# A change to a kernel

A Trainium2 kernel in raw Bass. Each change is traced through the code before it is run; then its result is given, and at the end why.

## The inputs

From the reference program:

~~~python
D_MODEL = 1024
BATCH = 1
SEQ = 256
DEPTH = 2
D_POOL = D_MODEL // 2
POOL_WINDOWS = (2, 4, 8, 16)
N_POOL_GROUPS = len(POOL_WINDOWS)
POOL_GROUP = D_POOL // N_POOL_GROUPS
D_ATTN = D_MODEL // 2
HEAD_DIM = 64
N_HEADS = D_ATTN // HEAD_DIM
DILATED_PATTERNS = ((128, 1), (512, 4), (2048, 16))
Q_BLOCK = 128
D_IN = D_POOL + 3 * D_ATTN
D_FF = 2816
N_EXPERTS = 8
TOP_K = 2
D_FF_EXPERT = 3584
EPS = 1e-6
N_DENSE = (DEPTH + 1) // 2
N_MOE = DEPTH // 2
D_MIX = D_MODEL
N_HEADS_A = 4
N_HEADS_B = 4
N_HEADS_C = D_MIX // HEAD_DIM - N_HEADS_A - N_HEADS_B
ROPE_DIM = HEAD_DIM // 4
ROPE_THETA = 500000.0
MOBA_BLOCK = 256
MOBA_TOPK = 3
DSA_TOPK = 256
IDX_HEADS = 8
IDX_DIM = 64
N_MOD = 9
RMS_EPS = 1e-6
NEG = -1e30
D_IN_2 = sum(SPLIT_SIZES)
_drawn_inputs = setup_inputs
def setup_inputs(seed=0):
    out = dict(first_inputs(seed))
    for name, value in second_inputs(seed + 1).items():
        if name != "x":
            out[name + "_2"] = value
    return out
def setup_inputs(seed=0):
    import zlib
    import numpy as np
    out = dict(_drawn_inputs(seed))
    spreads = {}
    factors = {'b_ada_2': 2.671, 'norm_g_2': 2.771, 'qk_g_2': 8.0, 'out_g_2': 4.263}
    for name, (base, spread) in spreads.items():
        noise = np.random.default_rng([zlib.crc32(name.encode()), seed]).standard_normal(out[name].shape)
        drawn = base * np.exp(spread * noise) if base else spread * noise
        out[name] = __import__('jax').numpy.asarray(drawn.astype(out[name].dtype))
    for name, factor in factors.items():
        out[name] = (out[name] * factor).astype(out[name].dtype)
    return out
~~~

## The kernel

This version passes the check below. Parts that the changes do not touch are left out, as marked.

~~~python
from contextlib import ExitStack
import concourse.bass as bass
import numpy as np
from concourse import mybir
P = 128
T = 256
D = 1024
KB = D // P
TT = T // P
D_FF = 2816
D_FFX = 3584
NE = 8
IDX = 8
NS = 4
TILE = 3072
FB = TILE // KB // P
# ... lines 17 to 37 left out
OUTP = -(-KB // FB)
FF = D_FF // P
FX = D_FFX // P
# ... lines 41 to 44 left out
STREAM = [IN1, OUTP, FF, IN1, OUTP, NE * FX] + [FF, IN2, OUTP, FF] * 2
STARTS = [sum(STREAM[:i]) for i in range(len(STREAM) + 1)]
N_TILES = STARTS[-1]
IN_STAGE = (0, 3, 7, 11)
FFN_STAGE = (2, 5, 6, 9, 10, 13)
MOE_STAGE = 5
HEADS = {0: 0, 1: 2, 2: 3, 5: 6, 6: 7, 7: 9, 8: 10, 9: 11, 10: 13}
HEAD_AT = {n: i for i, n in enumerate(HEADS)}
SECOND_AT = {n: i for i, n in enumerate(n for n in HEADS if HEADS[n] in FFN_STAGE)}
CAT_ORDER = (0, 1, 2, 3, 4, 5, 6, 7), (4, 5, 6, 7, 0, 1, 2, 3)
CAT_FIRST = 4, 6
# ... lines 56 to 59 left out
SPLITS = [STARTS[i] - (STREAM[MOE_STAGE] if i > MOE_STAGE else 0) for i in range(len(STREAM) + 1)]
# ... lines 61 to 79 left out
def build(nc, x_in, wstream, astream, crow, wpool, wrouter, vectors, consts, out):
# ... lines 81 to 86 left out
    with ctx:
        def sb(name, shape, dtype=fp32):
            return ctx.enter_context(nc.sbuf_tensor(name, shape, dtype))
        def sem(name):
            return ctx.enter_context(nc.semaphore(name))
        w_parts = sb("w_parts", [P, 2, 2, TILE], fp32r)
        w_hi, w_lo = w_parts[:, 0], w_parts[:, 1]
        ring = sb("ring", [P, NS, TILE])
# ... lines 95 to 142 left out
        slot_out = nc.dram_tensor("slot_out", (NE * CAP, D), fp32).ap()
        mod = sb("mod", [P, 2, MODB])
        mod_all = mod[:, :, :].rearrange("p l b -> p (l b)")
        gs = sb("gs", [P, 6, KB])
        qkg = sb("qkg", [P, 8])
        both = sb("both", [P, 3 * KB + 1])
        hg = sb("hg", [P, 6, KB])
        ones = sb("ones", [P, P])
        cst = sb("cst", [P, N_CONST])
        vec = sb("vec", [P, N_VEC])
        wp = proj[:, 16:20, :].rearrange("p (g h) (i f) -> p (g h i) f", g=4, i=2)
        wr = sb("wr", [P, KB, NE])
        def C(name):
            a, w = CONST[name]
            return cst[:, a:a + w]
        def V(name, i=0, n=None):
            a, w = VEC[name]
            return vec[:, a + i:a + i + (n or 1)]
        ps = ctx.enter_context(nc.psum_tensor("ps", [P, 8, 512], fp32))
# ... lines 162 to 167 stand in the diff
        split_used = sem("split_used")
        ah_ready = sem("ah_ready")
        as_ready = sem("as_ready")
        ada_in = [sem(f"ada_in{s}") for s in range(ADA_SLOTS)]
        ada_used = sem("ada_used")
        crow_in = sem("crow_in")
        silu_row_ready = sem("silu_row_ready")
        x_loaded = sem("x_loaded")
        consts_loaded = sem("consts_loaded")
        stored = sem("stored")
        const_set = sem("const_set")
        x_ready = sem("x_ready")
        sq_ready = sem("sq_ready")
        ss_ready = sem("ss_ready")
        both_squares = sem("both_squares")
        both_roots = sem("both_roots")
        final_sq = sem("final_sq")
        final_ss = sem("final_ss")
        final_root = sem("final_root")
# ... lines 187 to 246 left out
        xup_lo = sem("xup_lo")
# ... lines 248 to 302 left out
        def moe_tile(n):
            return (STARTS[MOE_STAGE] + n) % NS, 16 * ((STARTS[MOE_STAGE] + n) // NS + 1)
# ... lines 305 to 308 left out
        UP = 2 * KB * P
# ... lines 310 to 318 left out
        def up_part(c):
            return 2 * c - 1 if c else 0
# ... lines 321 to 337 left out
        def tile_half(stage, i, h):
            w = 2 * D if stage in IN_STAGE[:2] and i >= IN1_F else TILE
# ... lines 340 to 344 left out
        def unit_tile(m, u):
            i, _, _, last = UNITS[m // 2][u]
            return SPLITS[IN_STAGE[m]] + i, last
# ... lines 348 to 363 left out
        def head_part(n, half):
            if HEADS[n] in FFN_STAGE:
                return slice(half * D, (half + 1) * D)
            cut = UP if n else TILE // 2
            return slice(half * cut, cut + half * (TILE - cut))
        def norm_at(n):
            return n - (n > 4)
        def head_half(n, k):
            if HEADS[n] not in FFN_STAGE and n:
                return {0: 0, UP // COLS: 1}.get(k)
            return {0: 0, KB // 2: 1}.get(k)
        Y_COUNT = {}
        done = 0
        for stage in Y_STAGE:
            if stage == MOE_STAGE:
                continue
            for k in range(KB):
                last = k == KB - 1 or (stage not in FFN_STAGE and k % FB == FB - 1)
                done += not last
                Y_COUNT[stage, k] = (last, SPLITS[stage + 1] if stage in FFN_STAGE
                                     else SPLITS[stage] + k // FB + 1) if last else (last, done)
# ... lines 385 to 409 stand in the diff
            sp.wait_ge(stored, 32)
        @block.gpsimd
        def _(pool):
            nc.gpsimd.memset(ones[:, :], 1.0).then_inc(const_set, 1)
            nc.gpsimd.memset(win[0][:, :, 0:16], 0.0).then_inc(const_set, 1)
            nc.gpsimd.memset(win[1][:, :, 0:16], 0.0).then_inc(const_set, 1)
            nc.gpsimd.memset(upad[:, :, 0:16], 0.0).then_inc(const_set, 1)
            pool.wait_ge(const_set, 4)
            def row():
                pool.dma_start(silu_row, crow).then_inc(crow_in, 16)
            def norm(n):
                for i in range(3):
                    pool.wait_ge(sq_ready, KB * norm_at(n) + 2 * i + 2)
                    nc.gpsimd.tensor_tensor(sq[:, 2 * i, :], sq[:, 2 * i, :], sq[:, 2 * i + 1, :], ALU.add)\
                        .then_inc(pair_ready, 1)
            def ada_first(g):
                at = g * ADA_PER
                for i in range(ADA_SLOTS):
                    if at:
                        pool.wait_ge(ada_used, at)
                    pool.dma_start(ada_w[:, i, :], astream[at + i]).then_inc(ada_in[i], 16)
            def ada_rest(g):
                at = g * ADA_PER
                with nc.gpsimd.Fori(1, ADA_PER // ADA_SLOTS) as r:
                    for i in range(ADA_SLOTS):
                        pool.wait_ge(ada_used, r * ADA_SLOTS + (at + i - ADA_SLOTS + 1))
                        pool.dma_start(ada_w[:, i, :], astream[bass.ds(r * ADA_SLOTS + (at + i), 1), :, :]
                                       .rearrange("a p n -> p (a n)")).then_inc(ada_in[i], 16)
            def windows(m):
# ... lines 439 to 452 left out
                nc.gpsimd.tensor_tensor(sq[:, 0:4, :], sq[:, 0:4, :], upad[:, :, 16:16 + T],
                                        ALU.subtract).then_inc(d_ready, 1)
# ... lines 455 to 482 left out
            def token_rows():
# ... lines 484 to 486 left out
                for j in range(2):
                    for tt in range(TT):
                        nc.gpsimd.indirect_dma_start(
                            slot_rows[:, :], bass.IndirectOffsetOnAxis(ap=slot_of[:, j, tt:tt + 1], axis=0),
# ... lines 491 to 493 left out
                for tt in range(TT):
                    for j in range(2):
                        nc.gpsimd.indirect_dma_start(
                            ytok[:, tt, j, :], None, slot_out[:, :],
                            bass.IndirectOffsetOnAxis(ap=slot_of[:, j, tt:tt + 1], axis=0)).then_inc(rows_back, 16)
# ... lines 499 to 518 left out
            ropes(2)
            sticks(2)
            pool.wait_ge(as_ready, KB * (SPLIT_INPUTS.index("c2") + 1))
            row()
            ada_first(2)
            norm(7)
            ada_rest(2)
            ada_first(3)
            norm(8)
            ada_rest(3)
            norm(9)
            ropes(3)
            sticks(3)
            norm(10)
        @block.scalar
        def _(act):
            nc.scalar.preload_act_table_set("natural_log_exp_and_others")
            act.wait_ge(x_loaded, 16 * 2)
            act.wait_ge(const_set, 4)
            def head(n, half, unused=True):
# ... lines 539 to 544 stand in the diff
                    .then_inc(head_hi, 1)
            def inverse_root(dst, log, squares, eps, scale=1.0):
                after(act, "act", nc.scalar.activation(log, squares, ACT.Ln, scale=scale, bias=eps))
                return nc.scalar.activation(dst, log, ACT.Exp, scale=-0.5)
            def norm(n):
                early = n in NORM_AFTER.values()
                if n in (2, 5, 6, 8, 9):
                    nc.scalar.preload_act_table_set("natural_log_exp_and_others")
                if n in HEADS and n and not early:
                    head(n, 0)
                    head(n, 1)
                if n == 5:
                    act.wait_ge(both_roots, 1)
                for k in range(KB):
                    if n:
                        act.wait_ge(x_ready, KB * (n - 1 - (n == 5)) + k + 1)
                    nc.scalar.activation(sq[:, k, :], xT[:, k, :], ACT.Square,
                                         scale=both[:, KB + k:KB + k + 1] if n == 5 else D ** -0.5)\
                        .then_inc(sq_ready, 1)
                if early and HEADS[n] not in FFN_STAGE:
# ... lines 565 to 577 left out
                if n in HEADS:
                    if n == 0:
                        head(n, 1)
                    act.sem_inc(hi_ready, 1 if HEADS[n] in FFN_STAGE else 2)
                if n < 3:
                    split_input(f"n{n}", hT, h_ready, KB * n)
                elif n >= 5:
# ... lines 585 to 589 left out
                                    3 * ((n - 5) % 3) * KB + k + 1]
                        nc.scalar.activation(a_hi[:, k, :], sq[:, k, :], ACT.Identity, bias=shift)\
                            .then_inc(ah_ready, 1)
                        if n == 5:
                            nc.scalar.activation(hT[:, k, :], xT[:, k, :], ACT.Square).then_inc(final_sq, 1)
                if n in HEADS:
                    stage = HEADS[n]
                    if stage in FFN_STAGE:
                        second(n, 1).then_inc(hi_ready, 1)
                    else:
                        hi_tile(stage, 1)
            def second(n, half):
                stage, at = HEADS[n], slice(half * D, (half + 1) * D)
                r, q = (STARTS[stage] + 1) % NS, (SPLITS[stage] + 1) % 2
                act.wait_ge(split_used, SPLITS[stage])
                act.wait_ge(tile_in[r], 16 * ((STARTS[stage] + 1) // NS + 1))
                return nc.scalar.activation(w_hi[:, q, at], ring[:, r, at], ACT.Copy)
            def split_input(name, src, ready, before):
                for k in range(KB):
                    act.wait_ge(ready, before + k + 1)
# ... lines 610 to 615 stand in the diff
            def hi_tile(stage, i):
                if i < STREAM[stage]:
                    for h in range(2):
                        hi_half(stage, i, h)
            def hi_half(stage, i, h):
                q = SPLITS[stage] + i
                if q >= 2:
                    act.wait_ge(split_used, q - 1)
                hi(stage, i, *tile_half(stage, i, h))
            def hi_outproj(stage):
                for i in range(2, OUTP):
                    hi_tile(stage, i)
            def in_copies(m, first=0, end=None):
                stage = IN_STAGE[m]
                for n, (i, kind, at, last) in list(enumerate(UNITS[m // 2]))[first:end]:
                    bank = unit_bank(m, n)
                    wait_unit(act, m, n)
                    if kind == "v":
                        cols, (v, tt) = IN_COLS[m // 2], at
                        a, b = sum(cols[:v]), sum(cols[:v + 1])
# ... lines 636 to 645 left out
                    if last:
                        if i + 2 < STREAM[stage]:
                            hi_tile(stage, i + 2)
                        elif m >= 2 and i + 2 == STREAM[stage]:
# ... lines 650 to 818 left out
                        cat_hi(m, range(4))
                softmax_units(m, between)
                cat_norm(m)
            def copy_sticks(m, pair):
                act.wait_ge(co_ready, 8 * (m - 2) + 2 * pair + 2)
                nc.scalar.activation(cat[:, 4 + pair, :], ps[:, 4 + pair % 2, 0:T], ACT.Copy)\
                    .then_inc(co_copied, 1)
            def ffn(f, n):
                base, stage = chunks_before(f), FFN_STAGE[f]
                q0, i0 = SPLITS[stage], STARTS[stage]
                def chunk(c, r=0, last=False):
                    s, nx = (i0 + c) % NS, (i0 + c + 1) % NS
                    rt_ = 16 // NS
                    if c and not last:
                        act.wait_ge(gu_ready, r + (base + c))
                        act.wait_ge(tile_in[nx], r * rt_ + 16 * ((i0 + c + 1) // NS + 1))
                        nc.scalar.activation(w_hi[:, (q0 + c + 1) % 2, 0:UP], ring[:, nx, 0:UP], ACT.Copy)\
                            .then_inc(hi_ready, 1)
                    if last and f in NORM_AFTER:
                        act.wait_ge(gu_ready, base + c)
# ... lines 839 to 845 stand in the diff
                    if base + c >= 2:
                        act.wait_ge(hid_ready, r + (base + c - 1))
                    gu = ps[:, gu_bank(c):gu_bank(c) + 2, :]
                    nc.scalar.activation(sm[:, c % 2::2, :], gu[:, :, T:2 * T], ACT.Copy).then_inc(gu_copied, 1)
                    if f == 2 and c == 0:
                        act.wait_ge(final_ss, 1)
                        inverse_root(norm_s[:, 0, :], norm_s[:, 0, :], ps[:, FINAL_BANK, 0:T], V("eps"), 1.0 / D)\
                            .then_inc(final_root, 1)
                    act.wait_ge(gu_added, r + (base + c + 1))
                    nc.scalar.activation(sg[:, c % 2, :], sg[:, c % 2, :], ACT.Silu).then_inc(sg_ready, 1)
                lead, rounds = ffn_loop(n)
                for c in range(lead):
                    chunk(c)
                    if c == 0 and f in (0, 2, 3):
                        act.wait_ge(crow_in, 16 * ((0, 2, 3).index(f) + 1))
                        nc.scalar.activation(silu_row, silu_row, ACT.Silu).then_inc(silu_row_ready, 1)
                for c in range(lead, n - 1):
                    chunk(c)
                chunk(n - 1, last=True)
            def up_hi_half(n, r, half):
                s, n_in = moe_tile(n)
                act.wait_ge(tile_in[s], r * (16 * FX // NS) + n_in)
                nc.scalar.activation(up_hi[:, n % 2, half * D:(half + 1) * D], ring[:, s, half * D:(half + 1) * D],
# ... lines 869 to 875 stand in the diff
                for n in range(2):
                    for half in range(2):
                        up_hi_half(n, 0, half)
            def moe_wide():
                for _ in range(PIECES * (NE - 1)):
                    act.sem_inc(ye_out, 16)
                with nc.scalar.Fori(0, NE) as e, nc.scalar.Fori(0, FX // NS) as r:
                    for j in range(NS):
                        c = e * FX + r * NS + j
                        act.wait_ge(gu_wide, c + 1)
                        act.wait_ge(hid_wide, c + 1)
                        nc.scalar.activation(sg[:, j % 2, :], ps[:, 4 + j % 2, 0:T], ACT.Silu)\
                            .then_inc(sg_wide, 1)
            def tokens(n_e, r, half, bank):
                act.wait_ge(xg_ready, r * 2 + (2 * n_e + half + 1))
                nc.scalar.activation(he_hi[:, n_e % 2, 4 * half:4 * half + 4, 0:CAP],
                                     ps[:, bank, 0:4 * CAP].rearrange("p (k c) -> p k c", k=4), ACT.Copy)\
                    .then_inc(xg_hi, 1)
            def moe_fast():
# ... lines 895 to 981 left out
        def _(dve):
            dve.wait_ge(x_loaded, 16 * 2)
            dve.wait_ge(const_set, 4)
            def head(n, half):
                at = head_part(n, half)
                r, q = STARTS[HEADS[n]] % NS, SPLITS[HEADS[n]] % 2
                dve.wait_ge(head_hi, 2 * HEAD_AT[n] + half + 1)
                nc.vector.tensor_tensor(w_lo[:, q, at], ring[:, r, at], w_hi[:, q, at], ALU.subtract)\
                    .then_inc(head_lo, 1)
            def norm(n):
# ... lines 992 to 994 left out
                elif n < 3:
# ... lines 996 to 1001 left out
                if n in SECOND_AT:
                    stage = HEADS[n]
                    dve.wait_ge(second_hi, SECOND_AT[n] + 1)
                    q = (SPLITS[stage] + 1) % 2
                    nc.vector.tensor_tensor(w_lo[:, q, 0:D], ring[:, (STARTS[stage] + 1) % NS, 0:D],
                                            w_hi[:, q, 0:D], ALU.subtract).then_inc(second_lo, 1)
# ... lines 1008 to 1019 left out
                def rest(k):
                    dve.wait_ge(ah_ready, KB * e + k + 1)
                    if n >= 5:
                        dve.wait_ge(normed, KB * (n - 5) + k + 1)
                        at = s_at(k)
                        nc.vector.scalar_tensor_tensor(
                            a_lo[:, k, :], sq[:, k, :], mod[:, (n - 5) // 3, at:at + 1], a_hi[:, k, :],
                            ALU.add, ALU.subtract).then_inc(as_ready, 1)
                    else:
                        dve.wait_ge(h_ready, KB * n + k + 1)
                        nc.vector.tensor_tensor(a_lo[:, k, :], hT[:, k, :], a_hi[:, k, :],
                                                ALU.subtract).then_inc(as_ready, 1)
# ... lines 1032 to 1042 left out
                if n in HEADS:
                    stage = HEADS[n]
                    dve.wait_ge(head_lo, 2 * HEAD_AT[n] + 2)
                    if stage in FFN_STAGE:
                        dve.sem_inc(split_ready, 1)
                        lo(stage, 1, D, UP, 2 * SPLITS[stage] + 1, False)
                    else:
                        dve.sem_inc(split_ready, 2)
                        dve.sem_inc(tile_used, 1)
                        lo_tiles(stage, [1])
            def lo(stage, i, a, b, n, free):
                dve.wait_ge(hi_ready, n + 1)
                q = (SPLITS[stage] + i) % 2
                nc.vector.tensor_tensor(w_lo[:, q, a:b], ring[:, (STARTS[stage] + i) % NS, a:b],
                                        w_hi[:, q, a:b], ALU.subtract).then_inc(split_ready, 1)
                if free:
                    dve.wait_ge(split_ready, n + 1)
                    dve.sem_inc(tile_used, 1)
            def lo_tiles(stage, tiles):
                for i in tiles:
                    for h in range(2):
                        lo(stage, i, *tile_half(stage, i, h), 2 * (SPLITS[stage] + i) + h, h == 1)
# ... lines 1065 to 1114 left out
            def cat_rest(m, p):
# ... lines 1116 to 1118 left out
                nc.vector.tensor_tensor(a_lo[:, k, :], cat[:, k, :], a_hi[:, k, :],
                                        ALU.subtract).then_inc(as_ready, 1)
            def cat_norm(m):
                first = CAT_FIRST[m // 2]
                if m >= 2:
                    for p in range(first):
                        cat_scaled(m, p)
                    for p in range(first):
# ... lines 1127 to 1129 left out
                cat_scaled(m, first)
                for p in range(first + 1, KB):
# ... lines 1132 to 1135 left out
            def lo_outproj(m, j, h):
                stage = IN_STAGE[m] + 1
                lo(stage, j, h * TILE // 2, (h + 1) * TILE // 2, 2 * (SPLITS[stage] + j) + h, h == 1)
            def mixer1(m):
                u, stage = 4 * m, IN_STAGE[m]
                first = CAT_FIRST[0]
# ... lines 1142 to 1155 left out
                for p in range(first):
# ... lines 1157 to 1159 left out
                for p in range(first):
# ... lines 1161 to 1164 left out
            def mixer2(m):
                l = m - 2
                tiles = STREAM[IN_STAGE[m]]
# ... lines 1168 to 1234 left out
                def softplus(h):
# ... lines 1236 to 1243 left out
                    nc.vector.tensor_tensor(st_d[:, n % 2, 1, :], st_d[:, n % 2, 0, :], z,
                                            ALU.subtract).then_inc(sp_ready, 1)
# ... lines 1246 to 1270 left out
            def ffn(f, n):
                base, stage = chunks_before(f), FFN_STAGE[f]
                q0, i0 = SPLITS[stage], STARTS[stage]
                def ada_block(i, n_in, at):
                    dve.wait_ge(ada_in[i % ADA_SLOTS], n_in + 16 * (i // ADA_SLOTS + 1))
# ... lines 1276 to 1278 left out
                def chunk(c, r=0, last=False, blocks=()):
                    b = c % 2
                    if c and not last:
                        n_part = 2 * q0 + up_part(c + 1)
                        dve.wait_ge(hi_ready, r * 2 + (n_part + 1))
                        nc.vector.tensor_tensor(w_lo[:, (q0 + c + 1) % 2, 0:UP],
                                                ring[:, (i0 + c + 1) % NS, 0:UP],
                                                w_hi[:, (q0 + c + 1) % 2, 0:UP], ALU.subtract)\
                            .then_inc(split_ready, 1)
                    if last and f in NORM_AFTER:
                        for half in range(2 if HEADS[NORM_AFTER[f]] in FFN_STAGE else 1):
# ... lines 1290 to 1292 left out
                    nc.vector.tensor_tensor(w_lo[:, (q0 + c) % 2, UP:TILE], ring[:, (i0 + c) % NS, UP:TILE],
                                            w_hi[:, (q0 + c) % 2, UP:TILE], ALU.subtract)\
                        .then_inc(split_ready, 1)
                    dve.wait_ge(split_ready, r * 2 + (n_part + 1))
                    dve.sem_inc(tile_used, 1)
# ... lines 1298 to 1312 left out
                    nc.vector.tensor_tensor(hid_lo[:, b, :], hid[:, b, :], hid_hi[:, b, :], ALU.subtract)\
                        .then_inc(hid_ready, 1)
                lead, rounds = ffn_loop(n)
                if f in ADA_FFN:
                    b0 = ADA_FFN.index(f) * ADA_PER
                    assert lead - 1 + 2 * NS * rounds == ADA_PER and 2 * NS % ADA_SLOTS == 0
# ... lines 1319 to 1327 left out
                        final_scaled(c - FINAL_AT - 1)
                chunk(n - 1, last=True)
                if f in ADA_FFN:
                    modulation(ADA_FFN.index(f))
            def both_norms():
                g = V("final", 0, KB)
                after(dve, "dve", nc.vector.tensor_tensor(both[:, 0:KB], g, g, ALU.mult))
                nc.vector.tensor_scalar(both[:, 0:KB], both[:, 0:KB], EPS, 1.0 / D, ALU.add, ALU.mult)\
                    .then_inc(both_squares, 1)
                after(dve, "dve", nc.vector.tensor_tensor(both[:, 2 * KB:3 * KB], gs[:, 0, :], g, ALU.mult))
                after(dve, "dve", nc.vector.tensor_scalar(both[:, 3 * KB:3 * KB + 1], V("eps"), EPS, None, ALU.mult))
            def final_scaled(i):
                if i == 1:
                    dve.wait_ge(final_root, 1)
                if 1 <= i <= KB // 2:
                    for k in (2 * i - 2, 2 * i - 1):
                        nc.vector.scalar_tensor_tensor(xT[:, k, :], xT[:, k, :], V("final", k), norm_s[:, 0, :],
                                                       ALU.mult, ALU.mult).then_inc(x_ready, 1)
            def up_lo_half(n, r, half):
                s, _ = moe_tile(n)
# ... lines 1348 to 1354 stand in the diff
                nc.vector.tensor_tensor(wd_lo[:, n % 2, :], ring[:, s, UP:TILE], wd_hi[:, n % 2, :],
                                        ALU.subtract).then_inc(signal, 1)
            def moe_wide():
                slots()
                gates()
                dve.sem_inc(hid_wide, 2)
                dve.sem_inc(y_added, 1)
                with nc.vector.Fori(0, NE) as e:
                    nc.vector.tensor_tensor(
                        diag.rearrange("p (t c) -> p t c", t=TT),
                        C("ident").unsqueeze(1).broadcast_to([P, TT, P]),
                        rt[:, 3, :, bass.ds(e, 1)].broadcast_to([P, TT, P]), ALU.mult).then_inc(diag_wide, 1)
                    dve.wait_ge(gate_wide, e + 1)
                    nc.vector.tensor_copy(gate, ps[:, 6, 0:T]).then_inc(gate_copied, 1)
                    with nc.vector.Fori(0, FX // NS) as r:
                        for j in range(NS):
                            c, b = e * FX + r * NS + j, j % 2
                            dve.wait_ge(sg_wide, c + 1)
                            dve.wait_ge(tile_used, c + (STARTS[MOE_STAGE] - 1))
# ... lines 1374 to 1379 stand in the diff
                                .then_inc(hid_wide, 1)
                    dve.wait_ge(tile_used, e * FX + (STARTS[MOE_STAGE] + FX))
                    for b in range(4):
                        x2 = xT[:, 2 * b:2 * b + 2, :]
                        if b == 0:
                            dve.wait_ge(y_added, e * 4 + 1)
                        nc.vector.tensor_tensor(x2, x2, ps[:, b, :].rearrange("p (h t) -> p h t", h=2),
                                                ALU.add).then_inc(y_added, 1)
                dve.wait_ge(y_added, 4 * NE + 1)
                dve.sem_inc(x_ready, KB)
            def tokens(n_e, r, half, bank):
                dve.wait_ge(xg_hi, r * 2 + (2 * n_e + half + 1))
                at = slice(4 * half, 4 * half + 4)
                nc.vector.tensor_tensor(he_lo[:, n_e % 2, at, 0:CAP],
                                        ps[:, bank, 0:4 * CAP].rearrange("p (k c) -> p k c", k=4),
# ... lines 1395 to 1400 stand in the diff
                                            rt[:, 3, tt, e:e + 1], ALU.is_equal, ALU.mult).then_inc(gplace_ready, 1)
                def mix(tt, j):
                    if j == 0:
                        dve.wait_ge(rows_back, 16 * 4)
                        nc.vector.tensor_scalar(ytok[:, tt, 0, :], ytok[:, tt, 0, :], rt[:, 9, tt, 0:1], None,
                                                ALU.mult).then_inc(scaled_row, 1)
                    else:
                        dve.wait_ge(scaled_row, tt + 1)
                        nc.vector.scalar_tensor_tensor(ytok[:, tt, 0, :], ytok[:, tt, 1, :], rt[:, 10, tt, 0:1],
                                                       ytok[:, tt, 0, :], ALU.mult, ALU.add).then_inc(mixed_ready, 1)
                def add(i, half, bank):
                    dve.wait_ge(ys_ready, 2 * i + half + 1)
                    x4 = xT[:, 4 * half:4 * half + 4, :]
                    dve.wait_ge(ys_added, 2 * i + half + 1)
                    nc.vector.tensor_tensor(x4, x4, ps[:, bank:bank + 2, :].rearrange("p b (h t) -> p (b h) t", h=2),
                                            ALU.add).then_inc(ys_added, 1)
                def expert(n_e, r, last=False):
                    for c in range(FX):
                        n = n_e * FX + c
# ... lines 1420 to 1425 left out
                        if not (last and c == FX - 1):
                            down_lo(n + 1, r, tile_used)
                        dve.wait_ge(xhid_hi, r * FX + (n + 1))
                        nc.vector.tensor_tensor(hid_lo[:, n % 2, 0:CAP], ps[:, 6, 0:CAP], hid_hi[:, n % 2, 0:CAP],
                                                ALU.subtract).then_inc(xhid_lo, 1)
# ... lines 1431 to 1451 left out
                for half in range(2):
                    dve.wait_ge(ys_added, 4 + half)
                    dve.sem_inc(x_ready, KB // 2)
            def moe():
                dve.sem_inc(xmul_ready, 2)
                dve.sem_inc(xhid_lo, 2)
                dve.sem_inc(ys_added, 1)
# ... lines 1459 to 1469 left out
            def router():
# ... lines 1471 to 1495 left out
                nc.vector.tensor_tensor(d, m2, m1, ALU.subtract).then_inc(route_exp_in, 1)
# ... lines 1497 to 1535 left out
            def modulation(g):
# ... lines 1537 to 1553 left out
                dve.sem_inc(mod_done, 1)
# ... lines 1555 to 1580 left out
        def _(pe):
# ... lines 1582 to 1590 left out
            def parts(stage, i, a, b):
                q = (SPLITS[stage] + i) % 2
                return w_hi[:, q, a:b], w_lo[:, q, a:b]
            def wait_half(stage, i, k):
                if k % (KB // 2) == 0:
                    pe.wait_ge(split_ready, 2 * (SPLITS[stage] + i) + k // (KB // 2) + 1)
# ... lines 1597 to 1687 left out
            def between_units(m, n):
# ... lines 1689 to 1713 left out
                for i in INDEX_JOBS.get(n, ()):
# ... lines 1715 to 1720 left out
                    elif i == 8:
                        pe.wait_ge(rope_ready, len(PAIRS) * (l + 1))
                        pe.wait_ge(ir_ready, at)
                    elif i >= 12:
                        pe.wait_ge(ir_ready, at - 3)
                    elif 2 <= i < 8:
# ... lines 1727 to 1729 left out
            def outproj1(m):
                stage, u = IN_STAGE[m] + 1, 4 * m
                def blocks(i, p):
                    k = CAT_ORDER[0][p]
                    wait_input(f"c{m}", p)
                    pe.wait_ge(split_ready, 2 * (SPLITS[stage] + i) + k // (KB // 2) + 1)
# ... lines 1736 to 1769 left out
            def outproj(m):
                stage = IN_STAGE[m] + 1
                pe.wait_ge(cat_ready, KB * m + CAT_FIRST[1])
                pe.wait_ge(split_ready, 2 * SPLITS[stage] + 2)
# ... lines 1774 to 1853 left out
            def sums(m, part):
# ... lines 1855 to 1863 left out
                elif part < 2:
                    pe.wait_ge(csq_ready, 3 * m + part + 1)
                    head_sums(css_ready, cat_sq, ((4, 5, 6, 7), (0, 1))[part], part == 0, part == 1)
                elif part == 3:
# ... lines 1868 to 1885 left out
            def head_sums(ready, squares, blocks, first=True, last=True, at=0):
                for i, b in enumerate(blocks):
                    ins = mm(SS[0:16, at:at + T], C("headsel")[:, b * 16:(b + 1) * 16], squares[:, b, :],
                             start=first and i == 0, stop=last and i == len(blocks) - 1,
# ... lines 1890 to 1944 left out
            def ffn(f, n, norm_n):
                base, stage = chunks_before(f), FFN_STAGE[f]
                q0 = SPLITS[stage]
                def up(c, r=0):
                    if c > 1:
                        pe.wait_ge(split_ready, r * 2 + (2 * q0 + up_part(c) + 1))
                    if base + c >= 2:
                        pe.wait_ge(hid_ready, r + (base + c - 1))
                    for k, g in [(k, g) for k in range(KB) for g in range(2)] if c < 2 else \
# ... lines 1954 to 1958 left out
                        if c == 1 and (k, g) == (KB // 2, 0):
                            pe.wait_ge(split_ready, 2 * q0 + up_part(1) + 1)
# ... lines 1961 to 1968 left out
                def down(c, r=0):
                    pe.wait_ge(hid_ready, r + (base + c + 1))
                    pe.wait_ge(split_ready, r * 2 + (2 * q0 + down_part(c, n) + 1))
                    for d in range(KB):
                        at = UP + d * P
                        ins = mm3(Y[:, d, :], parts(stage, c, at, at + P),
                                  (hid_hi[:, c % 2, :], hid_lo[:, c % 2, :]),
                                  c == 0 and d % 2 == 0, c == n - 1)
                        if c == n - 1 and d < KB - 1:
                            ins.then_inc(y_done, 1)
                    ins.then_inc(split_used, 1)
                lead, rounds = ffn_loop(n)
                up(0)
                if f == 2:
                    final_sum()
                for c in range(1, lead):
                    up(c)
                    if f == 2 and c == 1:
                        pe.wait_ge(final_root, 1)
                    down(c - 1)
                for c in range(lead, n - 1):
                    up(c)
                    down(c - 1)
                up(n - 1)
                down(n - 2)
                down(n - 1)
# ... lines 1995 to 2014 left out
                pe.wait_ge(mask_ready, 1)
                m0, m1 = rt[:, 0, 0, :], rt[:, 0, 1, :]
                before = C("strict")[:, 0:P]
                mm(ps[:, 7, 0:NE], before, m0, start=True, stop=True)
                mm(ps[:, 7, NE:2 * NE], before, m1, start=True, stop=False)
                mm(ps[:, 7, NE:2 * NE], ones[:, :], m0, start=False, stop=True)
                mm(ps[:, 7, 2 * NE:3 * NE], ones[:, :], m0, start=True, stop=False)
                mm(ps[:, 7, 2 * NE:3 * NE], ones[:, :], m1, start=False, stop=True).then_inc(pos_ready, 1)
                fill(0, 2)
                pe.wait_ge(ht_copied, 4)
            def moe_wide():
                t0 = STARTS[MOE_STAGE]
                def up(j, c, n_in):
                    s, b = (t0 + j) % NS, j % 2
                    pe.wait_ge(tile_in[s], n_in)
                    w = ring[:, s, 0:UP].rearrange("p (k g f) -> p k g f", k=KB, g=2)
                    pe.wait_ge(hid_wide, c + 1)
                    for g in range(2):
                        for k in range(KB):
# ... lines 2034 to 2041 stand in the diff
                        ins = mm(Y[:, d, :], w[:, d, :], hid[:, b, :], start=first and d % 2 == 0,
                                 stop=False, skip_group_check=True)
                    ins.then_inc(tile_used, 1)
                with nc.tensor.Fori(0, NE) as e:
                    pe.wait_ge(diag_wide, e + 1)
                    for tt in range(TT):
                        ins = mm(ps[:, 6, tt * P:(tt + 1) * P], ones[:, :], diag[:, tt * P:(tt + 1) * P],
                                 start=True, stop=True)
                    ins.then_inc(gate_wide, 1)
                    pe.wait_ge(y_added, e * 4 + 1)
                    def at(c):
                        return e * FX + c, e * (16 * FX // NS) + moe_tile(c)[1]
# ... lines 2054 to 2066 stand in the diff
                        ins = mm(ps[:, bank, (k % 4) * CAP:(k % 4 + 1) * CAP], htok[:, tt, k * P:(k + 1) * P],
                                 place[:, tt, 0:CAP], start=tt == 0, stop=tt == TT - 1)
                ins.then_inc(xg_ready, 1)
            def moe_fast():
                def turn(n, r):
                    pe.wait_ge(xmul_ready, r * FX + (n + 3))
                    pe.wait_ge(xhid_lo, r * FX + (n + 2))
                    nc.tensor.transpose(ps[:, 6, 0:CAP], hid[0:CAP, n % 2, 0:P], C("ident")[0:CAP, 0:CAP]).then_inc(xturn_ready, 1)
                def up(n, r, first=False):
                    b, n_e = n % 2, n // FX
# ... lines 2077 to 2083 stand in the diff
                            turn(n - 1, r)
                        at = slice(k * T, (k + 1) * T)
                        ins = mm3(ps[0:CAP, 4 + b, 0:T], (he_hi[:, n_e % 2, k, 0:CAP], he_lo[:, n_e % 2, k, 0:CAP]),
                                  (up_hi[:, b, at], up_lo[:, b, at]), k == 0, k == KB - 1)
                    ins.then_inc(xup_done, 1)
                def down(n, r):
                    b, c, bank = n % 2, n % FX, 2 * (n // FX % 2)
                    pe.wait_ge(xhid_lo, r * FX + (n + 3))
                    pe.wait_ge(tile_used, r * FX + (STARTS[MOE_STAGE] + n + 1))
                    for i, (h, w) in enumerate(((hid_hi, wd_hi), (hid_hi, wd_lo), (hid_lo, wd_hi))):
                        for half in range(2):
                            ins = mm(ps[0:CAP, bank + half, :], h[:, b, 0:CAP], w[:, b, half * D // 2:(half + 1) * D // 2],
                                     start=c == 0 and i == 0, stop=c == FX - 1 and i == 2, skip_group_check=True)
                    ins.then_inc(xdown_done, 1)
                def turn_rows(n_e, half):
                    for k in range(4 * half, 4 * half + 4):
                        ins = nc.tensor.transpose(ps[:, 7, (k % 4) * CAP:(k % 4 + 1) * CAP],
                                                  rows[0:CAP, k * P:(k + 1) * P], C("ident")[0:CAP, 0:CAP])
                    ins.then_inc(xg_ready, 1)
                def turn_back(half, bank):
# ... lines 2104 to 2114 left out
                def expert(n_e, r, last=False):
                    for c in range(FX):
# ... lines 2117 to 2119 left out
                        else:
                            up(n + 1, r)
                        if n_e > 1 and c == 0:
                            pe.wait_ge(ye_ready, 2 * (n_e - 1))
                        down(n, r)
# ... lines 2125 to 2146 left out
                pe.sem_inc(xdown_done, 2)
                pe.sem_inc(xturn_ready, 2)
                up(0, 0, first=True)
# ... lines 2150 to 2183 left out
def _proj_tiles(w):
# ... lines 2185 to 2187 left out
    return w.reshape(KB, P, n, COLS).transpose(2, 1, 0, 3).reshape(n, P, TILE)
def _value_tiles(w):
    n = w.shape[1] // 256
    t = w.reshape(KB, P, n, 256).transpose(2, 1, 0, 3).reshape(n, P, 2 * D)
    return np.concatenate([t, np.zeros((n, P, TILE - 2 * D), np.float32)], axis=2)
# ... lines 2193 to 2201 left out
        at, w = CONST[name]
# ... lines 2203 to 2243 left out
def kernel(**inputs):
# ... lines 2245 to 2247 left out
    stream = np.empty((N_TILES, P, TILE), np.float32)
    at = 0
# ... lines 2250 to 2274 left out
    assert at == N_TILES
# ... lines 2276 to 2281 left out
    host = {
        "x_in": a["x"][0].T.reshape(KB, P, T).transpose(1, 0, 2),
        "wstream": stream,
# ... lines 2285 to 2300 left out
~~~

## The check

Each version is built for the chip and then run in the instruction-level simulator with its race detector on. The run must end, and the outputs must be finite and agree with the reference within bounds. A version can fail by a data race, a semaphore race, a deadlock, NaN or inf, wrong values, a read of memory that it has not written, or a refusal by the build. The simulator fills memory that was never written with NaN and refuses most reads of bytes that still belong to an earlier tile.

## Change 1, to the kernel above

~~~diff
--- before.py
+++ after.py
@@ -162,6 +162,9 @@
         Y = ps[:, 0:4, :].rearrange("p b (h t) -> p (b h) t", h=2)
         SS = ps[:, 6, :]
         tile_in = [sem(f"tile_in{s}") for s in range(NS)]
+        up_used = sem("up_used")
+        xup_first = sem("xup_first")
+        down_in = [sem(f"down_in{s}") for s in range(NS)]
         tile_used = sem("tile_used")
         hi_ready = sem("hi_ready")
         split_ready = sem("split_ready")
@@ -385,25 +388,38 @@
         block = ctx.enter_context(nc.Block())
         @block.sync
         def _(sp):
-            def load(s, i):
-                sp.dma_start(ring[:, s, :], wstream[i]).then_inc(tile_in[s], 16)
+            def load(i, up, down):
+                s = i % NS
+                if up:
+                    sp.dma_start(ring[:, s, 0:UP], wstream[i, :, 0:UP]).then_inc(tile_in[s], 16)
+                if down:
+                    sp.dma_start(ring[:, s, UP:TILE], wstream[i, :, UP:TILE]).then_inc(down_in[s], 16)
+            def up_free(i):
+                stage = max(n for n in range(len(STREAM)) if STARTS[n] <= i)
+                if stage == MOE_STAGE:
+                    sp.wait_ge(up_used, i - STARTS[stage] + 1)
+                elif stage in FFN_STAGE:
+                    sp.wait_ge(split_ready, 2 * SPLITS[stage] + up_part(i - STARTS[stage]) + 1)
+                else:
+                    sp.wait_ge(tile_used, i + 1)
             sp.dma_start(vec[:, :], vectors).then_inc(x_loaded, 16)
             sp.dma_start(xT[:, :, :], x_in).then_inc(x_loaded, 16)
-            load(0, 0)
-            load(1, 1)
+            for i in range(2):
+                load(i, True, True)
             for dst, src in ((cst[:, :], consts), (wp[:, :, :], wpool), (wr[:, :, :], wrouter)):
                 sp.dma_start(dst, src).then_inc(consts_loaded, 16)
-            for s in range(2, NS):
-                load(s, s)
-            rounds = N_TILES // NS
-            with nc.sync.Fori(1, rounds) as r:
-                for s in range(NS):
-                    sp.wait_ge(tile_used, r * NS + (s - NS + 1))
-                    sp.dma_start(ring[:, s, :], wstream[bass.ds(r * NS + s, 1), :, :]
-                                 .rearrange("a p n -> p (a n)")).then_inc(tile_in[s], 16)
-            for i in range(rounds * NS, N_TILES):
+            for i in range(2, NS):
+                load(i, True, True)
+            first = STARTS[MOE_STAGE] + NS
+            for i in range(NS, N_TILES):
+                if i != first + 1:
+                    up_free(i - NS)
+                    load(i, True, False)
+                if i == first:
+                    up_free(i + 1 - NS)
+                    load(i + 1, True, False)
                 sp.wait_ge(tile_used, i - NS + 1)
-                load(i % NS, i)
+                load(i, False, True)
             for a, b in ((0, 6), (6, KB)):
                 sp.wait_ge(x_ready, KB * 10 + b)
                 sp.dma_start(out[:, a:b, :], xT[:, a:b, :]).then_inc(stored, 16)
@@ -539,6 +555,8 @@
                 stage, at = HEADS[n], head_part(n, half)
                 q = SPLITS[stage]
                 act.wait_ge(tile_in[STARTS[stage] % NS], 16 * (STARTS[stage] // NS + 1))
+                if at.stop > UP:
+                    act.wait_ge(down_in[STARTS[stage] % NS], 16 * (STARTS[stage] // NS + 1))
                 if q >= 2 and unused:
                     act.wait_ge(split_used, q - 1)
                 nc.scalar.activation(w_hi[:, q % 2, at], ring[:, STARTS[stage] % NS, at], ACT.Copy)\
@@ -610,6 +628,8 @@
                     nc.scalar.activation(a_hi[:, k, :], src[:, k, :], ACT.Copy).then_inc(ah_ready, 1)
             def hi(stage, i, a, b):
                 act.wait_ge(tile_in[(STARTS[stage] + i) % NS], 16 * ((STARTS[stage] + i) // NS + 1))
+                if b >= UP:
+                    act.wait_ge(down_in[(STARTS[stage] + i) % NS], 16 * ((STARTS[stage] + i) // NS + 1))
                 q = SPLITS[stage] + i
                 nc.scalar.activation(w_hi[:, q % 2, a:b], ring[:, (STARTS[stage] + i) % NS, a:b], ACT.Copy)\
                     .then_inc(hi_ready, 1)
@@ -839,7 +859,7 @@
                         for half in range(2 if HEADS[NORM_AFTER[f]] in FFN_STAGE else 1):
                             head(NORM_AFTER[f], half, unused=False)
                     act.wait_ge(split_used, r + (q0 + c - 1))
-                    act.wait_ge(tile_in[s], r * rt_ + 16 * ((i0 + c) // NS + 1))
+                    act.wait_ge(down_in[s], r * rt_ + 16 * ((i0 + c) // NS + 1))
                     nc.scalar.activation(w_hi[:, (q0 + c) % 2, UP:TILE], ring[:, s, UP:TILE], ACT.Copy)\
                         .then_inc(hi_ready, 1)
                     act.wait_ge(gu_ready, r + (base + c + 1))
@@ -869,7 +889,7 @@
                                      ACT.Copy).then_inc(xup_hi, 1)
             def down_hi(n, r):
                 s, n_in = moe_tile(n)
-                act.wait_ge(tile_in[s], r * (16 * FX // NS) + n_in)
+                act.wait_ge(down_in[s], r * (16 * FX // NS) + n_in)
                 nc.scalar.activation(wd_hi[:, n % 2, :], ring[:, s, UP:TILE], ACT.Copy).then_inc(xdown_hi, 1)
             def moe_first():
                 act.wait_ge(split_used, SPLITS[MOE_STAGE])
@@ -1348,7 +1368,8 @@
                 dve.wait_ge(xup_hi, r * (2 * FX) + (2 * n + half + 1))
                 at = slice(half * D, (half + 1) * D)
                 nc.vector.tensor_tensor(up_lo[:, n % 2, at], ring[:, s, at], up_hi[:, n % 2, at],
-                                        ALU.subtract).then_inc(xup_lo, 1)
+                                        ALU.subtract)\
+                    .then_inc(xup_lo if half == 0 else xup_first if n < 2 else up_used, 1)
             def down_lo(n, r, signal):
                 s, _ = moe_tile(n)
                 dve.wait_ge(xdown_hi, r * FX + (n + 1))
@@ -1374,6 +1395,7 @@
                             nc.vector.tensor_tensor(hid[:, b, :], sg[:, b, :], ps[:, 4 + b, T:2 * T], ALU.mult)\
                                 .then_inc(raw_wide, 1)
                             dve.wait_ge(raw_wide, c + 1)
+                            dve.sem_inc(up_used, 1)
                             if j == 0:
                                 dve.wait_ge(gate_copied, e + 1)
                             nc.vector.tensor_tensor(hid[:, b, :], hid[:, b, :], gate, ALU.mult)\
@@ -1395,6 +1417,8 @@
                                         he_hi[:, n_e % 2, at, 0:CAP], ALU.subtract).then_inc(xg_lo, 1)
             def moe_fast():
                 dve.wait_ge(xdown_first, 1)
+                dve.wait_ge(xup_first, 2)
+                dve.sem_inc(up_used, 2)
                 dve.sem_inc(tile_used, 1)
                 def spot(e, tt):
                     nc.vector.tensor_scalar(gplace[:, tt, 0:CAP], C("slots"), rt[:, 1, tt, e:e + 1],
@@ -2034,8 +2058,9 @@
                             ins = mm(ps[:, 4 + b, g * T:(g + 1) * T], w[:, k, g, :], hT[:, k, :],
                                      start=k == 0, stop=k == KB - 1)
                     ins.then_inc(gu_wide, 1)
-                def down(j, c, first=False):
+                def down(j, c, n_in, first=False):
                     s, b = (t0 + j) % NS, j % 2
+                    pe.wait_ge(down_in[s], n_in)
                     pe.wait_ge(hid_wide, c + 3)
                     w = ring[:, s, UP:].rearrange("p (d f) -> p d f", d=KB)
                     for d in range(KB):
@@ -2054,13 +2079,14 @@
                     for c in range(NS):
                         up(c, *at(c))
                         if c:
-                            down(c - 1, at(c - 1)[0], first=c == 1)
+                            down(c - 1, *at(c - 1), first=c == 1)
                     with nc.tensor.Fori(0, FX // NS - 1) as r:
                         for j in range(NS):
                             n, n_in = at(NS + j)
                             up(j, r * NS + n, r * 16 + n_in)
-                            down(NS + j - 1, r * NS + at(NS + j - 1)[0])
-                    down(FX - 1, at(FX - 1)[0])
+                            n, n_in = at(NS + j - 1)
+                            down(NS + j - 1, r * NS + n, r * 16 + n_in)
+                    down(FX - 1, *at(FX - 1))
             def gather(half, bank):
                 for k in range(4 * half, 4 * half + 4):
                     for tt in range(TT):
@@ -2077,7 +2103,12 @@
                     pe.wait_ge(xmul_ready, r * FX + (n + 1))
                     for k in range(KB):
                         if k % 4 == 0:
-                            pe.wait_ge(xup_lo, r * (2 * FX) + (2 * n + k // 4 + 1))
+                            if k == 0:
+                                pe.wait_ge(xup_lo, n + 1)
+                            elif n < 2:
+                                pe.wait_ge(xup_first, n + 1)
+                            else:
+                                pe.wait_ge(up_used, n + 1)
                             if n % FX == 0:
                                 pe.wait_ge(xg_lo, r * 2 + (2 * n_e + k // 4 + 1))
                         if k == 4 and not first:
~~~

### Trace

1. The hunks, in the order of the diff.
 - Semaphores: adds `up_used`, `xup_first` and four `down_in[s]`.
 - SP: `load` becomes two DMAs (columns 0:2048 and 2048:3072 of a ring slot). The `Fori` becomes a Python loop. `up_free` chooses the wait for the up half, and the order is special at `first`.
 - ACT `head` and `hi`: an added `down_in` wait. ACT FFN `chunk` and `down_hi`: `tile_in` replaced by `down_in`.
 - DVE `up_lo_half`: the increment is now `xup_lo`, `xup_first` or `up_used`. `moe_wide` increments `up_used`. `moe_fast` waits on `xup_first` and adds 2 to `up_used`.
 - PE `moe_wide` `down`: a `down_in` wait, with `n_in` passed in. PE `moe_fast` `up`: new waits for each half.

2. Sizes and legality. `UP = 2 * KB * P` = 2048 = 2·D, and TILE = 3072. The two slices cover a slot exactly, so no column is left unwritten. Both DMAs span 128 partitions with plain fp32 rows and increment by 16. SBUF does not grow. Six semaphores are added; the Trainium skill states 256 per NeuronCore, and the existing total cannot be formed from the printed lines.

3. Could a reader start before its half has landed? `hi` with columns 0:1536 waits only on `tile_in`, and those columns lie in the up half. With 1536:3072, `b >= UP` adds `down_in`. A value tile has w = 2·D, so its second half ends at b = 2048. The test is `>=`, so it also waits on `down_in`, although nobody reads that tail. That matters for write-after-write: the next down DMA into the slot follows `tile_used`, which follows this wait. In `head`, FFN halves stop at 1024 and 2048 and skip the wait; a non-FFN half stopping at 3072 takes it. `second` reads 0:2048 with `tile_in`. The FFN chunk reads `UP:TILE` after `down_in`, and 0:UP of the next tile after `tile_in[nx]`. Every printed reader waits for its half.

4. Counts on the per-slot semaphores. Each tile adds 16 once to `tile_in[s]` and once to `down_in[s]`, so `16 * (index // NS + 1)` fits both. Could two DMAs on one semaphore be in flight together? The up DMA of tile i follows consumption of the up half of i−4, which followed its landing; the down DMA follows `tile_used`, reached after the `down_in` wait. One is in flight at a time.

5. Is an FFN up half overwritten while it is read? The wait is `split_ready >= 2 * SPLITS[stage] + up_part(c) + 1`. Relative to 2·SPLITS, the increments are: head +1 (up 0, after `head_lo`); `lo(stage, 1, D, UP, ...)` gives 2 (up 1); chunk 0 down gives 3; chunk 1 up 2 gives 4, its down 5. Up parts 0, 1, 2 need 1, 2, 4, and `up_part` = 0, 1, 3 plus one gives 1, 2, 4. The last up, c = 21, is 41 + 1 = 42; the downs of chunks 20 and 21 make 43 and 44 = 2·22. For c = 1, columns 0:D are read by the earlier `second_lo` subtraction on the same Vector queue, which the Trainium skill gives as strict FIFO; the D:UP subtraction follows it. ACT reads precede through `head_hi` for c = 0 and through `hi_ready` from c = 1 on. Closed.

6. MoE fast counts. For n = 0 and 1, half 1 raises `xup_first` to 2. `dve.wait_ge(xup_first, 2)` then `dve.sem_inc(up_used, 2)` accounts for both. For n = 2..223, each half 1 adds one, ending at 224 = 8·28. SP asks `up_used >= n + 1`: 1, 2, 3, ..., 224. ACT's ring reads come before, through `xup_hi`; the other half is an earlier DVE instruction. Half 0 alone now raises `xup_lo`, so `xup_lo >= n + 1` is the right count for PE.

7. The PE waits lost their `r` term: `pe.wait_ge(xup_lo, n + 1)`. If `r` were a loop register, a later trip would pass on an old count. The call of `expert` is left out. The printed `pe.wait_ge(ye_ready, 2 * (n_e - 1))` also has no `r`, which fits two banks reused by n_e and n_e−2 only if `n_e` runs over all experts in Python and r is 0. `n // FX` and `n % 2` are Python integers too. On the printed lines the dropped term is zero; this remains the weakest link.

8. MoE wide counts. DVE does `sem_inc(up_used, 1)` after `raw_wide >= c + 1`. That product followed `sg_wide`, which followed `gu_wide`, raised by the last up matmul of c. So PE has finished reading 0:UP. Across 8 × 7 × 4 trips the sum is 224. The preparatory `up_hi`/`up_lo` reads of tiles 0 and 1 sit earlier on DVE and before it on ACT.

9. PE wide indices. `at(c)` returns (count, n_in), and the new `down(j, c, n_in, first)` takes both in that order. For r = 0, j = 0: up is tile 4, down is tile 3. For r = 5, j = 3: up is tile 27, down is 26, with n_in + 80 for 20 tiles. Then `down(FX - 1, *at(FX - 1))` is tile 27. The rebinding of `n, n_in` comes after `up` has used them. Correct.

10. Can the SP order deadlock? Generally: U_i waits for the up of i−4, D_i waits for tile i−4. At `first` (MoE tile 4) the order is U4, U5, D4, D5, U6, D6. In wide, U5 needs `up_used` 2: PE runs up(0), up(1), using loaded tiles, with `hid_wide` preset to 2. D4 needs down(0), which follows up(1). D5 needs down(1), which follows up(2), still from the first four tiles. Later D_i needs down(i−4) and at most up(i−3), both issued earlier. In fast, the two up credits and one `tile_used` are given at entry, before the expert loop; later `tile_used` comes from `down_lo(n + 1, r, tile_used)`, on already issued loads. In an FFN, D_i needs down of i−4 after up of i−3, likewise issued. Each iteration issues both halves of one tile exactly once: `first + 1` skips only the U already issued. No cycle appears.

11. Down-half reuse: `tile_used` still follows the DVE subtraction of UP:TILE, or the wide PE down matmul. Its `tile_used` counts are unchanged.

12. Weighing. The riskiest new access is the early DMA into 0:UP of a slot whose down half is still in use; the `split_ready` and `up_used` thresholds close it, and the column ranges are disjoint. The dropped `r` and the unknown semaphore total leave doubt, without a printed failure. The forecast is that the version passes.

Verdict before the run: it passes the check (chance of passing: 84 in 100).

### Result

The version passed the check. It also gave the right result on a Trainium2 chip.

## Why change 1 passed

A near version failed with a data race:

~~~text
RaceCondition: Single-core race (core 0)
WRITE(ring) without proper synchronization with prior op WRITE(ring) that updates down_in0 to 32, but this WRITE only waited on down_in0 >= 16. Both are SDMA packets (numbered per (queue, engine) ring, over the whole run, in the order their producers registered them): prior is packets on HWDGE queue of SP (qSPDynamicHW) engines 0,1,2,3,4,5,6,7,8,9,10,11,12,13,14,15 (#14 on engine 0); current is packets on HWDGE queue of SP (qSPDynamicHW) engines 0,1,2,3,4,5,6,7,8,9,10,11,12,13,14,15 (#22 on engine 0): same ring (engine 0), but no packet from #14 up to (not including) #22 carries DMB or WB, and [cut]
[cut]
~~~

From that version to this one:

~~~diff
--- before.py
+++ after.py
@@ -629,5 +629,5 @@
             def hi(stage, i, a, b):
                 act.wait_ge(tile_in[(STARTS[stage] + i) % NS], 16 * ((STARTS[stage] + i) // NS + 1))
-                if b > UP:
+                if b >= UP:
                     act.wait_ge(down_in[(STARTS[stage] + i) % NS], 16 * ((STARTS[stage] + i) // NS + 1))
                 q = SPLITS[stage] + i
~~~

The place where it could most easily have broken is the reuse of a ring slot after a value tile. For such a tile `tile_half` sets `w = 2 * D`, which is 2048 = UP, so the copy's second half very likely ends at b = 2048 (the return line is left out). No compute instruction reads columns 2048:3072 there, yet `load` still writes them by their own DMA on `down_in`. `tile_used` is raised once the DVE subtraction of that half is done, and it alone releases the next down DMA. The order therefore needs `act.wait_ge(down_in[...])` in `hi`, reached through `if b >= UP:`; `hi_ready`, `split_ready` and `tile_used` carry it to SP.

The near version had `b > UP`, false at 2048. Its message names two writes of the ring: the prior takes `down_in0` to 32, the later had waited only for 16. Slot 0 reaches 32 with tile 4, so the pair is likely the down halves of tiles 4 and 8. The message says that sharing a queue and engine did not order them without a barrier; the Trainium skill's DMA page agrees that only the completion semaphore does.

Before the change one whole-slot DMA had one semaphore, so waiting for it also covered the tail. The near version on a chip: not run.

The trace in hindsight. The forecast was right. Step 3 decided it: it singled out b = 2048 and saw the wait as protection against a second write, not a read.

Step 11 is false in "`tile_used` still follows the DVE subtraction of UP:TILE": for a value tile the last subtraction ends at 2048 and reads none of UP:TILE, so only the wait in `hi` orders that write. Step 10 is false in "Each iteration issues both halves of one tile exactly once": the iteration at `first` issues two up halves and one down half, the next only a down half.

Step 7 guessed that `r` is 0 from left-out calls, step 3 used the left-out return of `tile_half`, and step 2 left the semaphore total open; the pass shows no fault from these on the check.

To carry over. When one DMA into a buffer is split in two with separate semaphores, check that each release of a part of the buffer follows the landing of that part, also where a tile's padding is written but never read, and test the boundary value of the condition that adds the wait.
